# A change to a kernel

A Trainium2 kernel in raw Bass. Each change is traced through the code before it is run; then its result is given, and at the end why.

## The inputs

From the reference program:

~~~python
D_MODEL = 1024
BATCH = 1
SEQ = 1024
DEPTH = 1
MLA_HEADS = 8
MLA_Q_LORA = 256
MLA_KV_LORA = 128
MLA_NOPE_DIM = 64
MLA_ROPE_DIM = 32
MLA_V_DIM = 64
ROPE_THETA = 10000.0
Q_BLOCK = 128
SC_DIM = 256
SC_WIDTH = 3
SSD_HEADS = 4
SSD_HEAD_DIM = 64
SSD_GROUPS = 2
SSD_STATE = 128
SSD_CONV_WIDTH = 4
SSD_CHUNK = 128
FFN_DIM = 2816
FFN_CONV_WIDTH = 3
NORM_EPS = 1e-6
MLA_QK_DIM = MLA_NOPE_DIM + MLA_ROPE_DIM
MLA_OUT = MLA_HEADS * MLA_V_DIM
SSD_DIM = SSD_HEADS * SSD_HEAD_DIM
SSD_CONV_DIM = SSD_DIM + 2 * SSD_GROUPS * SSD_STATE
SSD_IN = SSD_DIM + SSD_CONV_DIM + SSD_HEADS
IN_WIDTHS = (MLA_Q_LORA, MLA_KV_LORA, MLA_ROPE_DIM, SC_DIM, SC_DIM, SC_DIM, SSD_IN)
IN_SPLITS = tuple(int(v) for v in np.cumsum(IN_WIDTHS)[:-1])
D_IN = sum(IN_WIDTHS)
D_MIX = MLA_OUT + SC_DIM + SSD_DIM
N_HEADS_A = 4
HEAD_DIM_A = 64
W_A = N_HEADS_A * 2 * HEAD_DIM_A
N_HEADS_B = 4
HEAD_DIM_B = D_MODEL // 8
W_B = N_HEADS_B * HEAD_DIM_B
CONV_W = 4
MLSTM_CHUNK = 64
EPS = 1e-6
def setup_inputs(seed=0):
    out = dict(first_inputs(seed))
    for name, value in second_inputs(seed + 1).items():
        if name != "x":
            out[name + "_2"] = value
    return out
def setup_inputs(seed=0):
    import zlib
    import numpy as np
    out = dict(_drawn_inputs(seed))
    spreads = {}
    factors = {'norm_ffn_pre': 2.82,
     'norm_ffn_post': 11.037,
     'mla_q_norm': 8.0,
     'mla_kv_norm': 8.0,
     'ssd_conv_b': 7.781,
     'ssd_dt_bias': 22.368,
     'ssd_norm': 30.112,
     'norm_a_2': 111.666,
     'norm_b_2': 96.828,
     'ssd_a_log': 8.0,
     'ffn_conv_b': 4.972,
     'norm_post_2': 13.955}
    for name, (base, spread) in spreads.items():
        noise = np.random.default_rng([zlib.crc32(name.encode()), seed]).standard_normal(out[name].shape)
        drawn = base * np.exp(spread * noise) if base else spread * noise
        out[name] = __import__('jax').numpy.asarray(drawn.astype(out[name].dtype))
    for name, factor in factors.items():
        out[name] = (out[name] * factor).astype(out[name].dtype)
    return out
~~~

## The kernel

This version passes the check below. Parts that the changes do not touch are left out, as marked.

~~~python
from contextlib import ExitStack, contextmanager
import numpy as np
import concourse.bass as bass
from concourse import mybir
ALU = mybir.AluOpType
ACT = mybir.ActivationFunctionType
AX = mybir.AxisListType
F32 = mybir.dt.float32
F32R = mybir.dt.float32r
BF16 = mybir.dt.bfloat16
I32 = mybir.dt.int32
P = 128
S = 1024
D = 1024
KT = D // P
TT = S // P
HALF = 512
MLA_HEADS, QK_DIM, NOPE, ROPE = 8, 96, 64, 32
FFN = 2816
FT = FFN // P
SSD_HEADS = 4
DIFF_HEADS = 4
ML_HEADS = 4
EPS = 1e-6
LAM_INIT = 0.8 - 0.6 * float(np.exp(-0.3 * 0))
ML_UNITS = 6
MLA_GROUPS = 2 + 2 * TT
STAGE_UNITS = [("in", 18), ("mla", 4), ("out", 2 * KT), ("ffn_first", 8),
               ("ffn", 6 * (FT // 2 - 2)), ("ffn_tail", 4), ("ffn_last", 8),
               ("diff_first", 8), ("diff", 1 + 4 * (DIFF_HEADS - 1)), ("mlstm", 5 + ML_UNITS * (ML_HEADS - 1)),
               ("merge", 3 * KT), ("out2", 2 * KT)]
# ... lines 32 to 38 stand in the diff
    for name, n in stages:
        out[name] = at
        at += n
    return out, at
UNIT0, UNITS = starts(STAGE_UNITS)
assert UNITS % 2 == 0
GROUP0, GROUPS = starts(STAGE_GROUPS)
DIFF_HALVES, ML_HALVES = 12, 14
STAGE_HALVES = [("diff", DIFF_HALVES * (DIFF_HEADS - 1) + 10), ("mlstm_first", 8),
                ("mlstm", ML_HALVES * (ML_HEADS - 1) + 6)]
HALF0, _ = starts(STAGE_HALVES)
NORMS = [("mix_pre", 1), ("q", 2), ("kv", 1), ("ssd", 2)]
POST_SQUARES = [("mix_post", 2 * KT), ("ffn_post", 2 * KT)]
SQUARE0, _ = starts(POST_SQUARES)
NORM_TILES0, _ = starts(NORMS)
NORM_INDEX = {name: i for i, (name, _) in enumerate(NORMS)}
SPLITS = [("mix_pre", 8), ("kv", 1), ("q", 2), ("mix", 2 * KT), ("y", 8),
          ("merged", 8)]
SPLIT0, _ = starts(SPLITS)
VECTORS = [("norm_mix_pre", 8), ("norm_mix_post", 8), ("norm_ffn_pre", 8), ("norm_ffn_post", 8),
           ("norm_pre_2", 8), ("mla_q_norm", 2), ("mla_kv_norm", 1),
           ("ssd_norm", 2), ("sc_conv", 2 * 3), ("ssd_conv", 6 * 5), ("dt_bias", 1), ("a_log", 1),
           ("ssd_d", 2), ("ffn_conv", FT * 2 * 4), ("gate_bias", 1), ("ml_conv", ML_HEADS * 2 * 4),
           ("norm_a", 4), ("norm_b", 4), ("inv_freq", 1), ("phase", 1), ("turn", 1), ("sign", 1),
           ("eps", 1), ("low_rows", 1)]
VEC0, NVEC = starts(VECTORS)
CONVOLVED = [0, 2, 4, 1, 3, 5]
OUT2_ORDER = [0, 1, 7, 2, 3, 4, 5, 6]
SQUARES = ["ident", "ones", "below", "rope_sum", "ahead"]
def program(nc, wts, x_in, pos, vec_in, sq_in, aug_in, lam_in, gain_in, y_out):
    spill = nc.dram_tensor("x_spill", (P, KT * S), F32).ap()
    with ExitStack() as ctx:
# ... lines 71 to 75 left out
        def sem(name):
            return ctx.enter_context(nc.semaphore(name))
        X = at("X", 0, [P, KT, S])
        RAW = at("RAW", 32, [P, KT, S])
# ... lines 80 to 84 left out
        SQ = at("SQ", 152, [P, 2, S])
# ... lines 86 to 144 left out
        DVT0 = SQ[:, 0, :]
        DV = at("DV", 20, [P, TT, P])
# ... lines 147 to 151 left out
        GR = at("GR", 156, [P, S], F32R)
        GROWS = [RAW[0:8, n, :] for n in (0, 1, 2, 3, 6, 7)]
        GHIGH = RAW[0:8, 1, :].bitcast(F32R)
# ... lines 155 to 161 left out
        MVT, MV = DVT, DV
# ... lines 163 to 181 left out
        PG = ctx.enter_context(nc.psum_tensor("PG", [P, 2, S], F32))
        PT = ctx.enter_context(nc.psum_tensor("PT", [P, 2, HALF], F32))
        PO = ctx.enter_context(nc.psum_tensor("PO", [P, 2, HALF], F32))
        POf = PO[:, :, :].rearrange("p a n -> p (a n)")
        PTf = PT[:, :, :].rearrange("p a n -> p (a n)")
# ... lines 187 to 191 left out
        g_ready = sem("g_ready")
        g_free = [sem("g_free0"), sem("g_free1")]
        dve_step = sem("dve_step")
# ... lines 195 to 206 left out
            "c_sq", "c_sum1", "c_root1", "c_x", "c_x2", "c_x2u", "c_root2", "c_n", "c_hi", "c_lo"))
        p_ready, p_free = sem("p_ready"), [sem("p_free0"), sem("p_free1")]
        in_act, ssd_scored = sem("in_act"), sem("ssd_scored")
        xbc_ready = sem("xbc_ready")
        rows_act, rows_dve = sem("rows_act"), sem("rows_dve")
        pos_in, tab_r, tab_sin = sem("pos_in"), sem("tab_r"), sem("tab_sin")
        tab_done = sem("tab_done")
        ssd_rows, sel_set = sem("ssd_rows"), sem("sel_set")
        dd_ready, e_ready = sem("dd_ready"), sem("e_ready")
        pp_ready, pv_used, ssd_x = sem("pp_ready"), sem("pv_used"), sem("ssd_x")
        ssd_acc, ssd_y = sem("ssd_acc"), sem("ssd_y")
        bt_turned, bt_kept, left_set, left_exp = (sem(n) for n in (
            "bt_turned", "bt_kept", "left_set", "left_exp"))
        xs_ready, state_sum, state_kept, cf_exp, cf_ready = (sem(n) for n in (
            "xs_ready", "state_sum", "state_kept", "cf_exp", "cf_ready"))
        krot_t, krot_kept, krot_done = sem("krot_t"), sem("krot_kept"), sem("krot_done")
        m_neg, m_exp, m_prob = sem("m_neg"), sem("m_exp"), sem("m_prob")
        t_ready = sem("t_ready")
        t_free = sem("t_free")
        pv_half, att_free = sem("pv_half"), sem("att_free")
        f_act, f_silu, f_prod, f_hi, f_lo = (sem(n) for n in (
            "f_act", "f_silu", "f_prod", "f_hi", "f_lo"))
        spilled, aug_set, aug_k, lam_loaded, lam_prod, lam_exp, lam_ready = (sem(n) for n in (
            "spilled", "aug_set", "aug_k", "lam_loaded", "lam_prod", "lam_exp", "lam_ready"))
        d_q, d_k, d_v, d_vop = (sem(n) for n in ("d_q", "d_k", "d_v", "d_vop"))
        d_scores, d_neg, d_exp, d_prob, d_tready, d_tfree, d_half = (sem(n) for n in (
            "d_scores", "d_neg", "d_exp", "d_prob", "d_tready", "d_tfree", "d_half"))
        hb_ready = sem("hb_ready")
        hb_free = [sem("hb_free0"), sem("hb_free1")]
# ... lines 236 to 241 stand in the diff
            "m_conv", "m_taps", "m_q", "m_v", "m_o", "m_vop", "m_scores"))
        m_rows = sem("m_rows")
        m_mn, m_me, m_dd, m_e, m_pp, m_used, m_abs, m_h, m_sq, m_root, m_y, m_den = (
            sem(n) for n in ("m_mn", "m_me", "m_dd", "m_e", "m_pp", "m_used", "m_abs",
                             "m_h", "m_sq", "m_root", "m_y", "m_den"))
        m_wide = sem("m_wide")
        g_sig, g_done = sem("g_sig"), sem("g_done")
        x_back, gain_in_place = sem("x_back"), sem("gain_in_place")
        o_ready, o_square, o_root, o_scaled, o_done = (sem(n) for n in (
            "o_ready", "o_square", "o_root", "o_scaled", "o_done"))
        xt_turned, xt_kept = sem("xt_turned"), sem("xt_kept")
        y_stored = sem("y_stored")
        PRIMED = {"pool": [m_rows],
                  "pe": [pv_half, d_half, m_used],
                  "act": [att_free, d_o, d_exp],
                  "dve": [hb_free[0], hb_free[1], sq_sum, m_h, m_y, d_y, m_pp, g_done, d_prob, m_prob]}
        def primed(eng, semaphore, value):
            eng.wait_ge(semaphore, value + 1)
        def v(name, k=0):
            return vec[:, VEC0[name] + k:VEC0[name] + k + 1]
        class Groups:
            done = g_ready
            def __init__(self, stage, i=0, stride=0, first=0):
                self.base, self.i, self.stride = GROUP0[stage] + first, i, stride
                assert stride % 2 == 0
            def slot(self, k):
                return (self.base + k) % 2
            def psum(self, k):
                return PG[:, self.slot(k), :]
            def before(self, pe, k):
                n = (self.base + k) // 2
                if n or not isinstance(self.i, int):
                    pe.wait_ge(g_free[self.slot(k)], self.i * (self.stride // 2) + n)
            def ready(self, eng, k):
                eng.wait_ge(g_ready, self.i * self.stride + (self.base + k + 1))
            def free(self, k):
                return g_free[self.slot(k)]
            def wait_free(self, eng, k):
                eng.wait_ge(g_free[self.slot(k)],
                            self.i * (self.stride // 2) + ((self.base + k) // 2 + 1))
# ... lines 282 to 296 left out
        class Wide:
# ... lines 298 to 301 left out
            def psum(self, k):
                return (PTf, POf)[k % 2]
            def before(self, pe, k):
                pe.wait_ge(p_free[k % 2], self.i * (self.stride // 2) + (self.base + k) // 2)
            def ready(self, eng, k):
                eng.wait_ge(p_ready, self.i * self.stride + (self.base + k + 1))
            def free(self, k):
                return p_free[k % 2]
            def wait_free(self, eng, k):
                eng.wait_ge(p_free[k % 2], self.i * (self.stride // 2) + ((self.base + k) // 2 + 1))
        DOWN = 8
        def down_bank(wide, g, k):
            def bank(m):
                return (wide, 2 * (m // 4) + m % 2) if m % 4 < 2 else (g, k + 2 * (m // 4) + m % 2)
            return bank
        def down_banks(i, behind=0):
            return down_bank(Wide(FFN_WIDE + 2 - 4 * behind, i, 4), Groups("ffn", i, 8, first=-8 * behind), 2)
        FFN_WIDE = 8
        DIFF_WIDE = FFN_WIDE + 2 + 4 * (FFN_PAIRS - 2)
        IN_DT, IN_Q, IN_KV, IN_Z, IN_SC = 0, 1, 3, 7, 12
        IN_XBC = (4, 5, 6, 9, 10, 11)
        def mixer_bank(j):
            return (j + 1) % 2 if j < 4 else j % 2
        def last_bank(n):
            return PG[:, Groups("ffn_last").slot(n), halves(n // 2)]
        def last_free(pe, n):
            g = Groups("ffn_last")
            if n < 4:
                g.before(pe, n % 2)
# ... lines 331 to 337 stand in the diff
            return PG[:, k % 2, halves(1)] if j % 2 else PT[:, k % 2, :]
        def chain_tn(j, k):
            if j % 2 == 0:
                return PT[:, k % 2, :]
            return T[:, 1, halves(1)] if k % 2 else PO[:, 1, :]
        def half_square(m):
            return PT[:, m % 2, :] if m < KT else T[:, 1, halves(m)]
        def unit_slot(stage, k):
            return (UNIT0[stage] + k) % 2
        NDONE = {"q": 2, "kv": 3, "ssd": 5}
        def diff_scores(t, c):
            at = c * HALF if t < 4 else 0
            return PG[:, 0, at:at + (t + 1) * P]
        def diff_neg(t, c):
            return t + 1 if t < 4 else 4 + 2 * (t - 4) + c + 1
        def mla_group(i, t, hh):
            return MLA_GROUPS * i + 2 + 2 * t + hh
        def mla_bank(t, hh, q):
            return 2 * t + hh if t < 4 else 8 + 4 * (t - 4) + 2 * hh + q
        def chunk(j):
            return slice(j * P, (j // 4 + 1) * HALF)
        def weighted(j, hh):
            return PP[:, hh, j % 2, (j % 4) * P:]
        def halves(m):
            return slice((m % 2) * HALF, (m % 2 + 1) * HALF)
        class Halves:
            def __init__(self, stage, i=0, stride=0):
                self.base, self.i, self.stride = HALF0[stage], i, stride
                assert stride % 2 == 0 and self.base % 2 == 0
            def bank(self, m):
                return PG[:, 1, halves(m)]
            def free(self, m):
                return hb_free[m % 2]
            def before(self, pe, m):
                primed(pe, hb_free[m % 2], self.i * (self.stride // 2) + (self.base + m) // 2)
            def ready(self, eng, m):
                eng.wait_ge(hb_ready, self.i * self.stride + (self.base + m + 1))
# ... lines 375 to 400 left out
        def _(pool):
            for semaphore in PRIMED["pool"]:
                pool.sem_inc(semaphore, 1)
            pool.memset(zero[:, :], 0.0).then_inc(zero_set, 1)
            pool.wait_ge(zero_set, 1)
            def split_part(i, n, q, reused=True):
# ... lines 407 to 414 left out
                pool.tensor_tensor(WL[:, slot, part], WR[:, slot, part], WH[:, slot, part].bitcast(F32),
                                   ALU.subtract).then_inc(w_split, 1)
# ... lines 417 to 474 left out
            def split_out2(n):
                u, raw, place = UNIT0["out2"] + n, WR[:, n % 2, :], UNIT0["out2"] + n - 1
                pool.wait_ge(w_loaded[n % 2], 16 * (u // 2) + 16)
                for q in range(2):
# ... lines 479 to 487 left out
                    pool.tensor_tensor(lo, raw[:, part], hi.bitcast(F32), ALU.subtract).then_inc(w_split, 1)
# ... lines 489 to 492 left out
        def _(pe):
            for semaphore in PRIMED["pe"]:
                pe.sem_inc(semaphore, 1)
# ... lines 496 to 516 left out
            def projection(stage, g, k, u, hi, lo, i=0, stride=0, between=lambda: None):
                slot = unit(stage, u, i, stride)
                g.before(pe, k)
                product(g.psum(k), [(slot, b, hi[:, b, :], lo[:, b, :]) for b in range(KT)],
                        w_used[1], (1, KT // 2), lambda: unit(stage, u, i, stride, 1), between).then_inc(g_ready, 1)
            def first_pair(stage, g, k, name, hi=HH, lo=HL):
                for b in range(KT):
                    pe.wait_ge(s_lo, SPLIT0[name] + b + 1)
                    w = slice(b * P, (b + 1) * P)
                    for n in range(2):
                        slot = unit(stage, n, q=b // (KT // 2))
                        if b == 0:
                            g.before(pe, k + n)
# ... lines 530 to 542 left out
                        if b == KT - 1:
                            m.then_inc(g_ready, 1)
# ... lines 545 to 603 left out
            def turn_tiles(g, src):
                for t in range(TT):
                    g.before(pe, t)
# ... lines 607 to 609 left out
                    m.then_inc(g_ready, 1)
            def wait_split(name):
                pe.wait_ge(s_lo, SPLIT0[name] + dict(SPLITS)[name])
            def turn(out, src, first=None):
                for t in range(TT):
                    m = pe.transpose(out[:, t * P:(t + 1) * P], src[:, t * P:(t + 1) * P], ident)
                    if first is not None and t == 0:
                        m.then_inc(first, 1)
                return m
            pe.wait_ge(consts_ready, 1)
            g = Groups("x")
            for t in range(TT):
                pe.wait_ge(x_loaded[t], 16)
                g.before(pe, t)
                turn(g.psum(t), RAW[:, t, :]).then_inc(g_ready, 1)
            norm("mix_pre")
            def mixer_rows(grp, hh, wide, k):
                pe.wait_ge(sel_set, 2 * grp + hh + 1)
                wide.before(pe, k)
# ... lines 629 to 632 left out
            def mixer_tokens(grp, wide, k):
                pe.wait_ge(xbc_ready, (1, 4)[grp])
                wide.before(pe, k)
                turn(wide.psum(k), XBC[:, grp, :]).then_inc(p_ready, 1)
# ... lines 637 to 642 left out
            def rope_rows(wide, k):
                wide.before(pe, k)
# ... lines 645 to 719 left out
            def beside(half):
# ... lines 721 to 725 left out
                elif half == 9:
                    pe.wait_ge(ssd_rows, 1)
                    turn(Wide(0).psum(0), DR).then_inc(p_ready, 1)
# ... lines 729 to 765 left out
            def keys(p, k):
                g.before(pe, k)
                product(g.psum(k), [(slot, p, KNH[:, 0, :], KNL[:, 0, :])],
                        w_used[1] if p == 0 else w_used[0] if p == 3 else None).then_inc(g_ready, 1)
            def token_values(p, k):
                g.before(pe, k)
# ... lines 772 to 776 left out
                m.then_inc(g_ready, 1)
# ... lines 778 to 783 left out
            def queries(i, hh):
                slot = unit("mla", 1 + i // 2, q=i % 2)
                k = MLA_GROUPS * i + hh
                g.before(pe, k)
                product(g.psum(k), [(slot, 4 * (i % 2) + 2 * hh + b, QNH[:, b, :], QNL[:, b, :])
                                    for b in range(2)],
                        None if hh else w_used[1 - i % 2]).then_inc(g_ready, 1)
# ... lines 791 to 793 left out
            for i in range(MLA_HEADS // 2):
                def scores(t, hh):
                    n = mla_group(i, t, hh)
                    g.before(pe, n)
# ... lines 798 to 803 left out
                    pe.matmul(g.psum(n)[:, t * P:(t + 1) * P], identb[:, :], aheadb[:, :],
                              start=False, stop=True).then_inc(g_ready, 1)
# ... lines 806 to 847 left out
            g.before(pe, 0)
            g.before(pe, 1)
            for m in half_pair("out", 0, [g.psum(n)[:, halves(0)] for n in range(2)], 0,
                               lambda b: pe.wait_ge(s_lo, SPLIT0["mix"] + b + 1)):
                m.then_inc(g_ready, 1)
            for n in range(2, KT):
                g.before(pe, n)
                half_unit("out", n, g.psum(n)[:, halves(0)], 0).then_inc(g_ready, 1)
            for n in range(KT):
                g.before(pe, KT + n)
                half_unit("out", KT + n, g.psum(KT + n)[:, halves(1)], 1,
                          (lambda b: pe.wait_ge(s_lo, SPLIT0["mix"] + KT + b + 1)) if n == 0 else lambda b: None,
                          {0: lambda: chain_sum(0), 3: lambda: chain_sums(0, 4, KT)}.get(n, lambda: None))\
                    .then_inc(g_ready, 1)
                if n == 2:
                    chain_sums(0, 0, 4)
            def prologue(stage, g, wide, j, early, middle, late):
                outs = [g.psum(0), g.psum(1), PTf, POf]
                for n in range(2):
                    g.before(pe, n)
                half_pair(stage, 0, [outs[n][:, halves(0)] for n in range(2)], 0,
                          lambda b: pe.wait_ge(c_lo, KT * j + (b + 1)), early)
                for n in (2, 3):
                    wide.before(pe, n - 2)
                    half_unit(stage, n, outs[n][:, halves(0)], 0, mid=middle if n == 2 else lambda: None)
                late()
                for m in half_pair(stage, 4, [outs[n][:, halves(1)] for n in range(2)], 1,
                                   lambda b: pe.wait_ge(c_lo, KT * (j + 1) + (b + 1))):
                    m.then_inc(g_ready, 1)
# ... lines 877 to 881 left out
            def down(banks, u, pair, i=0, stride=0):
                pe.wait_ge(f_lo, 2 * pair + 2)
                for m in range(DOWN):
# ... lines 885 to 887 left out
                    bank.before(pe, k)
# ... lines 889 to 892 left out
            def down_part(h, m, x):
                n = KT * h + m
                slot = unit("ffn_last", 4 * h + m // 2, q=m % 2)
# ... lines 896 to 908 left out
                if x == 1:
                    ins.then_inc(g_ready, 1)
            def last_downs():
                pe.wait_ge(f_lo, 2 * (FFN_PAIRS - 1))
                for m in range(4):
                    down_part(0, m, 0)
                pe.wait_ge(f_lo, 2 * FFN_PAIRS)
                for m in range(4):
                    down_part(0, m, 1)
                for m in range(4, KT):
                    for x in range(2):
                        down_part(0, m, x)
                for m in range(KT):
                    for x in range(2):
                        down_part(1, m, x)
                    if m == 0:
                        chain_sum(2)
                    if m in (3, 4):
                        chain_sums(2, 2 * m - 6, 2 * m - 4)
                    if m == 5:
                        chain_sums(2, 4, KT)
            prologue("ffn_first", Groups("ffn_first"), Wide(FFN_WIDE), 0, lambda: chain_sum(1), lambda: None,
                     lambda: chain_sums(1, 0, KT))
            with pe.Fori(0, FFN_PAIRS - 2) as i:
                g = Groups("ffn", i, 8)
                gate_up(g, 0, 0, i, 6)
                down(down_banks(i), 2, i, i, 6)
                gate_up(g, 6, 4, i, 6)
            for x in range(2):
                gate_up(Groups("ffn_tail"), 2 * x, 2 * x, stage="ffn_tail")
            last_downs()
            g = Groups("diff")
            prologue("diff_first", g, Wide(DIFF_WIDE), 2, lambda: None, lambda: chain_sum(3),
# ... lines 942 to 950 stand in the diff
            def fill(hb, stage, unit0, n, i, stride, m0=None):
                u, h, part = n // 4, (n // 2) % 2, n % 2
                slot = unit(stage, unit0 + u, i, stride, part)
                bank = n // 2 if m0 is None else m0 + h
                out = hb.bank(bank)
                if part == 0:
                    hb.before(pe, bank)
                cut = slice(h * HALF, (h + 1) * HALF)
                for b in range(part * KT // 2, (part + 1) * KT // 2):
                    w = slice(b * P, (b + 1) * P)
                    m = pe.matmul(out, WH[:, slot, w], HH[:, b, cut], start=b == 0, stop=False)
                    if b == 0 and h == 0:
                        m.then_inc(w_used[1], 1)
                    if b == KT // 2 and h == 1:
                        m.then_inc(w_used[0], 1)
                    pe.matmul(out, WH[:, slot, w], HL[:, b, cut], start=False, stop=False)
                    m = pe.matmul(out, WL[:, slot, w], HH[:, b, cut], start=False, stop=b == KT - 1)
                if part == 1:
                    m.then_inc(hb_ready, 1)
            def turn_halves(hb, m0, src, through=()):
                for m in (m0, m0 + 1):
                    hb.before(pe, m)
                    for b in range(4):
                        t = 4 * (m % 2) + b
                        ins = pe.transpose(hb.bank(m)[:, b * P:(b + 1) * P],
                                           src[:, t * P:(t + 1) * P], ident)
                        if m == m0 and b < len(through):
                            ins.then_inc(through[b], 1)
                    ins.then_inc(hb_ready, 1)
            def spread(hb, m0, lhs, rhs):
                for m in (m0, m0 + 1):
                    hb.before(pe, m)
                    pe.matmul(hb.bank(m), lhs, rhs[:, halves(m)], start=True, stop=True)\
                      .then_inc(hb_ready, 1)
            def diff_head(i, last=False):
                hb = Halves("diff", i, DIFF_HALVES)
                def next_head(n):
                    fill(hb, "diff", 1, n, i, 4)
                def scores(t, c):
                    before = 2 * t + c - (1 if 1 <= t < 4 else c if t == 0 else 0)
                    primed(pe, d_exp, i * (2 * TT) + before)
# ... lines 992 to 1008 left out
                def values(h):
                    pe.wait_ge(d_tfree, i * 12 + (4 if h == 0 else 12))
                    if h == 0:
                        pe.wait_ge(d_vop, i + 1)
                        primed(pe, d_o, i)
                    for j in range(4 * h + 4):
                        a = max(0, j * P - h * HALF)
                        m = pe.matmul(PO[:, h, a:HALF], DV[:, j, :], DPT[:, j, a:HALF],
# ... lines 1017 to 1051 left out
            pe.wait_ge(gate_rows, 1)
            turn_halves(hb, 4, GR[:, :].bitcast(F32))
            pe.wait_ge(m_sel, 1)
            spread(hb, 6, selM[:, 0, :], GR)
            def mlstm_head(i, last=False):
# ... lines 1057 to 1063 left out
                def spread_wide(n):
                    for h in range(2):
                        m = pe.matmul(PT[:, h, :], selM[:, n, :], GR[:, halves(h)], start=True, stop=True)
                    m.then_inc(m_wide, 1)
                def scores(j):
                    primed(pe, m_pp, i * TT + j)
                    for h in range(j // 4, 2):
                        a = max(h * HALF, j * P)
                        m = pe.matmul(PG[:, 0, a:(h + 1) * HALF], MK[:, j * P:(j + 1) * P],
# ... lines 1073 to 1129 left out
            def mixers(g, k, u, i=0, stride=0):
                for n in range(2):
                    slot = unit("merge", u, i, stride, n)
                    g.before(pe, k + n)
                    product(g.psum(k + n), [(slot, 4 * n + b, YH[:, 4 * n + b, :], YL[:, 4 * n + b, :])
                                            for b in range(4)], (w_used[1], w_used[0])[n])\
                        .then_inc(g_ready, 1)
# ... lines 1137 to 1142 left out
            g = Groups("merge_last")
# ... lines 1144 to 1153 left out
            def by_columns(t0, b, u, place, before=lambda t: None):
                for h in range(2):
                    unit("out2", u, q=h)
                    for t in range(t0, t0 + 4):
                        if h == 0:
                            before(t)
# ... lines 1160 to 1162 left out
            def by_tokens(t0, b, u, place, before=lambda t: None):
                unit("out2", u, q=1)
                for t in range(t0, t0 + 4):
                    before(t)
# ... lines 1167 to 1174 left out
            def merged_out(t):
                if t >= 2:
                    Groups("merge_last").wait_free(pe, t)
# ... lines 1178 to 1212 left out
        def _(act):
            for semaphore in PRIMED["act"]:
                act.sem_inc(semaphore, 1)
            step = Steps(act, act_step)
            def root(name, width):
                act.wait_ge(n_sq_used, NORM_TILES0[name] + dict(NORMS)[name])
                act.activation(RS[:, :], POf, ACT.Sqrt, bias=v("eps"), scale=1.0 / width)\
# ... lines 1220 to 1295 left out
            def in_root(name, width, out):
                act.wait_ge(n_sq_used, NORM_TILES0[name] + dict(NORMS)[name])
                act.activation(out, POf, ACT.Sqrt, bias=v("eps"), scale=1.0 / width).then_inc(n_root, 1)
# ... lines 1299 to 1389 left out
            act.activation(KR[64:128, :], POf[64:128, :], ACT.Copy).then_inc(Wide(6).free(1), 1)
            Wide(6).wait_free(act, 1)
            act.sem_inc(krot_kept, 1)
# ... lines 1393 to 1420 left out
            for i in range(MLA_HEADS // 2):
                def exp(t, hh):
# ... lines 1423 to 1428 left out
                    act.sem_inc(g.free(n), 1)
# ... lines 1430 to 1449 left out
                act.activation(RAW[:, i, :], POf, ACT.Copy).then_inc(att_free, 1)
# ... lines 1451 to 1516 left out
            def last_square(n):
                Groups("ffn_last").wait_free(act, n)
# ... lines 1519 to 1544 left out
            g = Groups("diff")
            g.ready(act, 0)
            gb = VEC0["gate_bias"]
            act.activation(GROWS[0], g.psum(0)[32:40, :], ACT.Identity,
                           bias=vec[32:40, gb:gb + 1]).then_inc(forget_in, 1)
            act.activation(GROWS[5], g.psum(0)[0:8, :], ACT.Identity, bias=vec[0:8, gb:gb + 1])\
# ... lines 1551 to 1553 left out
            act.dma_start(flat[0], GROWS[0][0:4, :]).then_inc(forget_flat, 16)
# ... lines 1555 to 1568 left out
            for at in (0, 4):
                act.dma_start(GROWS[2][at:at + 4, :], flat[0]).then_inc(forget_back, 16)
# ... lines 1571 to 1576 left out
            act.activation(DVT0, wide.psum(1), ACT.Copy).then_inc(d_v, 1)
            act.wait_ge(d_v, 1)
            act.sem_inc(wide.free(1), 1)
            g.ready(act, 2)
            act.activation(RAW[:, 4, :], g.psum(2), ACT.Silu).then_inc(g.free(2), 1)
            def diff_head(i, last=False):
                hb = Halves("diff", i, DIFF_HALVES)
# ... lines 1584 to 1601 left out
                def next_half(m):
# ... lines 1603 to 1610 left out
                    if m == 5:
                        hb.wait_free(act, 4)
                        hb.wait_free(act, 5)
                        act.sem_inc(m_v if last else d_v, 1)
# ... lines 1615 to 1629 left out
                act.activation(SQ[:, 0, :], POf, ACT.Square).then_inc(d_sq, 1)
                act.wait_ge(d_sq, i + 1)
                primed(act, d_y, i)
                act.activation(DO[:, :], POf, ACT.Copy).then_inc(d_o, 1)
                for m in (8, 9) if last else (10, 11):
# ... lines 1635 to 1638 left out
                    act.sem_inc(hb.free(m), 1)
# ... lines 1640 to 1651 left out
            for n in range(2):
                for b in (0, 1) if n == 0 else (2, 3):
                    hb = Halves("diff", DIFF_HEADS - 1, DIFF_HALVES)
# ... lines 1655 to 1663 left out
            act.sem_inc(m_o, 1)
            convolved(0)
            for m in (6, 7):
# ... lines 1667 to 1669 left out
                act.sem_inc(hb.free(m), 1)
            def mlstm_head(i, last=False):
                hb = Halves("mlstm", i, ML_HALVES)
                def next_half(m):
                    hb.ready(act, m)
                    cut, src = halves(m), hb.bank(m)
                    if m < 4:
# ... lines 1677 to 1680 left out
                        if m % 2:
                            hb.wait_free(act, m - 1)
                            hb.wait_free(act, m)
                            act.sem_inc(m_conv, 1)
# ... lines 1685 to 1690 left out
                    if m == 5:
                        hb.wait_free(act, m - 1)
                        hb.wait_free(act, m)
                        act.sem_inc(m_v, 1)
                def merge_gate(m):
# ... lines 1696 to 1698 left out
                    if m % 2:
                        hb.wait_free(act, m - 1)
                        hb.wait_free(act, m)
                        act.sem_inc(g_sig, 1)
                for j in range(TT):
# ... lines 1704 to 1713 left out
                    if j == 1:
                        act.wait_ge(m_den, i)
                        act.wait_ge(m_wide, 2 * i + 1)
                        act.activation(ME[:, :], PTf, ACT.Exp).then_inc(m_me, 1)
# ... lines 1718 to 1730 left out
                act.activation(MR[0][:, :], PTf, ACT.Abs).then_inc(m_abs, 1)
                if last:
                    merge_gate(2)
                else:
                    next_half(7)
                    act.wait_ge(m_wide, 2 * i + 2)
                    act.activation(MN[:, :], PTf, ACT.Copy).then_inc(m_mn, 2)
# ... lines 1738 to 1744 left out
                    act.sem_inc(m_vop, 1)
# ... lines 1746 to 1749 left out
                else:
# ... lines 1751 to 1755 left out
                    act.sem_inc(m_o, 1)
                primed(act, m_y, i)
                for m in (4, 5) if last else (12, 13):
# ... lines 1759 to 1762 left out
                    act.sem_inc(hb.free(m), 1)
# ... lines 1764 to 1766 left out
            def merge_gates(g, k, n, done):
                for x, buf in enumerate((MS, MS2)):
# ... lines 1769 to 1771 left out
                    act.sem_inc(g.free(k + x), 1)
# ... lines 1773 to 1782 left out
            act.wait_ge(g_ready, GROUPS)
# ... lines 1784 to 1806 left out
        def _(dve):
            for semaphore in PRIMED["dve"]:
                dve.sem_inc(semaphore, 1)
# ... lines 1810 to 1820 left out
            def norm_split(name, vname, src, lo):
                dve.wait_ge(n_sq_used, NORM_TILES0[name] + 1)
                split(name, lambda k, out: dve.scalar_tensor_tensor(
                    out, src(k), v(vname, k), POf, ALU.mult, ALU.mult), lo)
            def split(name, make, lo):
                t0, n = SPLIT0[name], dict(SPLITS)[name]
                def low(k):
                    dve.wait_ge(s_hi, t0 + k + 1)
                    if name == "mix":
                        cut = halves(k // KT)
                        dve.tensor_tensor(lo[:, k % KT, cut], RAW[:, k % KT, cut],
                                          HH[:, k % KT, cut].bitcast(F32), ALU.subtract)\
# ... lines 1833 to 1836 left out
                    dve.tensor_tensor(lo[:, k, :], raw, HI[name][:, k, :].bitcast(F32),
                                      ALU.subtract).then_inc(s_lo, 1)
                if make is None:
                    for k in range(n):
                        dve.sem_inc(s_raw, 1)
# ... lines 1842 to 1860 left out
            def chain_start(j, squares):
                primed(dve, sq_sum, squares)
                dve.sem_inc(c_sq, 1)
# ... lines 1864 to 1880 left out
            def chain_low(j, k):
                cut = halves(j)
                dve.wait_ge(c_hi, KT * j + (k + 1))
                dve.tensor_tensor(HL[:, k, cut], chain_tn(j, k), HH[:, k, cut].bitcast(F32),
                                  ALU.subtract).then_inc(c_lo, 1)
# ... lines 1886 to 1906 left out
            def softplus(rows, raw, bias, n_act):
# ... lines 1908 to 1920 left out
                step(dve.tensor_tensor(s, s, l, ALU.subtract))
# ... lines 1922 to 1925 left out
            def angles():
                step(dve.tensor_scalar(ANG, KK, v("inv_freq"), None, ALU.mult))
                step(dve.tensor_scalar(KK, ANG, 1.0 / (2 * np.pi), v("turn"), ALU.mult, ALU.add))
                step(dve.tensor_scalar(KK, KK, 12582912.0, None, ALU.add))
                step(dve.tensor_scalar(KK, KK, 12582912.0, None, ALU.subtract))
# ... lines 1931 to 1936 left out
            def table():
# ... lines 1938 to 1940 left out
                dve.sem_inc(tab_done, 1)
# ... lines 1942 to 1950 left out
            def high_and_low(rows, high, out):
                step(dve.tensor_copy(high, rows))
                return dve.scalar_tensor_tensor(out, high.bitcast(F32), v("low_rows")[0:8], rows,
                                                ALU.mult, ALU.add)
# ... lines 1955 to 1990 left out
            def tokens_set(grp, wide, k):
# ... lines 1992 to 2003 left out
                dve.sem_inc(wide.free(k), 1)
# ... lines 2005 to 2075 left out
            for k in range(3):
                dve.sem_inc(s_raw, 1)
# ... lines 2078 to 2116 left out
            dve.tensor_tensor(KNL[:, 0, :], RAW[:, 2, :], KNH[:, 0, :].bitcast(F32), ALU.subtract)\
# ... lines 2118 to 2121 left out
            def ssd_normed(k):
                dve.wait_ge(ssd_spread, 1)
                dve.scalar_tensor_tensor(RAW[:, 6 + k, :], YS[:, k, :], v("ssd_norm", k), POf,
                                         ALU.mult, ALU.mult).then_inc(n_done, 1)
            g = Groups("kv")
            for p in range(MLA_HEADS // 2):
# ... lines 2128 to 2131 left out
                if p < 2:
                    dve.wait_ge(s_hi, SPLIT0["q"] + p + 1)
                    dve.tensor_tensor(QNL[:, p, :], RAW[:, p, :], QNH[:, p, :].bitcast(F32), ALU.subtract)\
# ... lines 2135 to 2224 left out
            def low(pair, x, hi=GH, lo=GL):
                tile_no = 2 * pair + x
                dve.wait_ge(f_hi, tile_no + 1)
                dve.tensor_tensor(lo[:, x, :], PRD[:, :], hi[:, x, :].bitcast(F32),
                                  ALU.subtract).then_inc(f_lo, 1)
# ... lines 2230 to 2253 left out
            def accumulate_half(n):
                g = Groups("ffn_last")
# ... lines 2256 to 2265 left out
            for m in range(KT - 2, KT):
                Groups("ffn_last").wait_free(dve, m)
# ... lines 2268 to 2290 left out
            for m in range(2 * KT - 2, 2 * KT):
                Groups("ffn_last").wait_free(dve, m)
# ... lines 2293 to 2302 left out
            step(dve.memset(GR[:, :].bitcast(F32), 0.0))
# ... lines 2304 to 2308 left out
            step(dve.memset(DQ[:, :, :], 0.0))
            step(dve.memset(DK[:, :, :], 0.0))
            dve.sem_inc(aug_k, 1)
            dve.wait_ge(lam_exp, 1)
            step(dve.tensor_tensor(cols[:, 8:9], cols[:, 8:9], cols[:, 9:10], ALU.subtract))
            dve.tensor_scalar(cols[:, 14:15], cols[:, 8:9], LAM_INIT, -1.0, ALU.add, ALU.mult)\
               .then_inc(lam_ready, 1)
            dve.wait_ge(lam_ready, 1)
            g = Groups("diff")
            dve.wait_ge(forget_flat, 16)
            flat = [FLAT[:, n, :] for n in range(5)]
            step(dve.tensor_scalar(flat[0], flat[0], -1.0, None, ALU.mult))
            softplus(flat, None, None, 3)
            dve.tensor_scalar(flat[0], flat[0], -1.0, None, ALU.mult).then_inc(forget_made, 1)
            def slopes():
                step(dve.tensor_scalar(DK[64:66, 0, :], DK[64:66, 0, :], 0.25, None, ALU.mult))
                step(dve.tensor_scalar(DK[0:2, 1, :], DK[0:2, 1, :], 0.25, None, ALU.mult))
            g.wait_free(dve, 0)
            step(dve.memset(GROWS[1], 1.0))
            dve.wait_ge(aug_loaded, 64)
            slopes()
            dve.sem_inc(aug_set, 1)
            def gate_sums():
                dve.wait_ge(forget_back, 32)
                step(dve.tensor_tensor_scan(GROWS[3], GROWS[1], GROWS[2], 0.0,
                                            ALU.mult, ALU.add))
                step(dve.tensor_tensor(GROWS[5], GROWS[5], GROWS[3], ALU.subtract))
            def gate_scan():
                step(dve.tensor_tensor_scan(GROWS[4], GROWS[5], GROWS[5], 0.0,
# ... lines 2338 to 2348 stand in the diff
                    high, low = ((ident[:, x:x + 1] if isinstance(head, int) else ident[:, bass.ds(head + x, 1)])
                                 for x in (c, c + 4))
                    ins = dve.tensor_tensor(selM[:, n, :], high.to_broadcast([P, P]),
                                            low.to_broadcast([P, P]), ALU.add)
                    if n == 0:
                        step(ins)
                    else:
                        ins.then_inc(m_sel, 1)
            class DiffHead:
                def __init__(self, i, last=False):
                    self.i, self.last = i, last
                    self.hb = Halves("diff", i, DIFF_HALVES)
                def maxima(self, t):
                    i, b = self.i, 4 + 2 * (t % 2)
                    dve.wait_ge(d_scores, i * (2 * TT) + (2 * t + 2))
                    both = PG[:, 0, :].rearrange("p (c n) -> p c n", c=2)[:, :, 0:(t + 1) * P]
                    dve.reduce_max(cols[:, b:b + 2], both, AX.X, negate=True).then_inc(d_neg, 1)
                def maximum(self, t, c):
                    i, b = self.i, 4 + 2 * (t % 2) + c
                    dve.wait_ge(d_scores, i * (2 * TT) + (2 * t + c + 1))
                    dve.reduce_max(cols[:, b:b + 1], diff_scores(t, c), AX.X, negate=True)\
                       .then_inc(d_neg, 1)
                def normalise(self, t):
                    i, b = self.i, 10 + 2 * (t % 2)
                    n = (t + 1) * P
                    primed(dve, d_exp, i * (2 * TT) + (2 * t + 2))
                    primed(dve, d_prob, i * TT + t)
                    step(dve.reciprocal(cols[:, 2:4], cols[:, b:b + 2]))
                    step(dve.tensor_tensor(cols[:, 3:4], cols[:, 3:4], cols[:, 14:15], ALU.mult))
                    step(dve.tensor_scalar(DP[:, t % 2, 0, 0:n], DP[:, t % 2, 0, 0:n],
# ... lines 2379 to 2396 left out
                def next_operands(self):
                    i, hb = self.i, self.hb
                    dve.wait_ge(d_k, i + 2)
                    slopes()
                    hb.wait_free(dve, 0)
                    hb.wait_free(dve, 1)
                    step(dve.tensor_scalar(DQ[0:64, 0, :], NQ[0:64, :], 0.125, None, ALU.mult))
                    dve.tensor_scalar(DQ[64:128, 1, :], NQ[64:128, :], 0.125, None, ALU.mult).then_inc(d_q, 1)
                    primed(dve, d_half, 2 * i + 2)
                    turned_halves(hb, 8, DV)
                    dve.sem_inc(d_vop, 1)
                def root_half(self, h):
                    dve.wait_ge(d_root, 2 * self.i + (h + 1))
                    step(dve.reciprocal(RS[:, halves(h)], RS[:, halves(h)]))
                def output(self):
                    i = self.i
                    primed(dve, d_o, i + 1)
                    head = ((lambda n: slice(i + n, i + n + 1)) if self.last else
                            (lambda n: bass.ds(i + n, 1)))
                    step(dve.scalar_tensor_tensor(DO[:, :], DO[:, :], vec[:, head(VEC0["norm_a"])],
                                                  RS[:, :], ALU.mult, ALU.mult))
                    dve.scalar_tensor_tensor(RAW[:, head(0), :], DO[:, :], 1.0 - LAM_INIT,
                                             RAW[:, head(4), :], ALU.mult, ALU.mult).then_inc(d_y, 1)
            def turned_halves(hb, m0, out):
                for m in (m0, m0 + 1):
                    hb.ready(dve, m)
                    dve.tensor_copy(out[:, 4 * (m % 2):4 * (m % 2) + 4, :],
                                    hb.bank(m).rearrange("p (t n) -> p t n", t=4))\
                       .then_inc(hb.free(m), 1)
                hb.wait_free(dve, m0)
# ... lines 2427 to 2444 stand in the diff
                    head.tile(t)
                head.normalise(TT - 1)
                head.next_operands()
                follower = DiffHead(i + 1)
                follower.tile(0)
                head.root_half(0)
                follower.tile(1)
                head.root_half(1)
                follower.tile(2)
                head.output()
            head = DiffHead(DIFF_HEADS - 1, True)
            for t in range(ROTATED, TT):
                head.tile(t)
            head.normalise(TT - 1)
            def mlstm_taps(head, n):
                dve.wait_ge(m_conv, 2 * head + (n + 1))
                for d in (1, 2, 3):
                    c = VEC0["ml_conv"] + 4 * n + 3 - d
                    w = (vec[:, c:c + 1] if isinstance(head, int) else vec[:, bass.ds(8 * head + c, 1)])
                    ins = dve.scalar_tensor_tensor(MC[n][:, d:], MR[n][:, 0:S - d], w, MC[n][:, d:],
                                                   ALU.mult, ALU.add)
                    if d < 3:
                        step(ins)
                    else:
                        ins.then_inc(m_taps, 1)
            def exponents(head):
                dve.wait_ge(m_mn, 2 * head + 2)
                blocks = [x[:, :].rearrange("p (t n) -> p t n", t=TT) for x in (MX, MN)]
                acol = (ACOL[:, :, head:head + 1] if isinstance(head, int) else
                        ACOL[:, :, bass.ds(head, 1)])
# ... lines 2475 to 2480 left out
            dve.sem_inc(m_vop, 1)
# ... lines 2482 to 2491 left out
            class LstmHead:
# ... lines 2493 to 2496 left out
                def decayed(self, j):
# ... lines 2498 to 2502 left out
                    dve.scalar_tensor_tensor(MP[:, j % 2, j * P:], PG[:, 0, j * P:],
                                             float(P) ** -0.5, MD[:, j % 2, j * P:],
                                             ALU.mult, ALU.mult).then_inc(m_pp, 1)
                def decayed_rest(self):
                    i = self.i
                    for j in range(MERGED, TT):
                        self.decayed(j)
                        if not self.last:
                            if j == MERGED:
                                dve.wait_ge(m_wide, 2 * i + 1)
                                select(i + 1)
# ... lines 2514 to 2517 left out
                def hidden(self):
# ... lines 2519 to 2524 left out
                    step(dve.tensor_tensor(MH[:, :], POf, den[:, :], ALU.mult))
# ... lines 2526 to 2563 left out
            def merge_tile(g, k, n, tile_no):
# ... lines 2565 to 2571 left out
                dve.sem_inc(g.free(k + 1), 1)
# ... lines 2573 to 2578 left out
            def split_merged(k0, k1):
                t0 = SPLIT0["merged"]
                primed(dve, g_done, k1)
                for k in range(k0, k1):
                    dve.sem_inc(s_raw, 1)
                for k in range(k0, k1):
                    dve.wait_ge(s_hi, t0 + k + 1)
                    dve.tensor_tensor(HL[:, k, :], RAW[:, k, :], HH[:, k, :].bitcast(F32), ALU.subtract)\
                       .then_inc(s_lo, 1)
            dve.wait_ge(g_ready, GROUP0["merge_last"])
            split_merged(0, KT - 2)
            for n in range(2):
                merge_tile(Groups("merge_last"), 2 * n, n, KT - 2 + n)
# ... lines 2592 to 2688 left out
def _vectors(a):
# ... lines 2690 to 2725 left out
    put("turn", 0, np.full(32, 0.25, np.float32), 64)
# ... lines 2727 to 2764 left out
~~~

## The check

Each version is built for the chip and then run in the instruction-level simulator with its race detector on. The run must end, and the outputs must be finite and agree with the reference within bounds. A version can fail by a data race, a semaphore race, a deadlock, NaN or inf, wrong values, a read of memory that it has not written, or a refusal by the build. The simulator fills memory that was never written with NaN and refuses most reads of bytes that still belong to an earlier tile. The race detector takes semaphore waits and drains, with what follows from them, as order. Queue order serves between TensorE's matmuls and transposes, except in the row-tile case below; on another engine it does not order a compute instruction's write after an earlier compute instruction's read, whatever the distance. It also counts as data races, when nothing orders them, two engines on one PSUM bank and 32-partition quadrant, reads included; two matmuls from different row tiles of one tiling mode into one bank and quadrant; and two Pool instructions in which different Q7 cores both read or both write the same 16 partitions, the cores being counted from each operand's start partition. A wait on an engine's compute instruction covers its earlier compute instructions. Most reads of SBUF or PSUM bytes last written under another tensor's name are refused, padding included.

## Change 1, to the kernel above

~~~diff
--- before.py
+++ after.py
@@ -32,7 +32,7 @@
 FFN_PAIRS = FT // 2
 STAGE_GROUPS = [("x", TT), ("in", 18), ("kv", 8), ("mla", MLA_GROUPS * 4),
                 ("out", 2 * KT), ("ffn_first", 2), ("ffn", 8 * (FFN_PAIRS - 2)), ("ffn_tail", 4),
-                ("ffn_last", 2 * KT), ("diff", 4),
+                ("ffn_last", 2 * KT), ("diff", 3),
                 ("merge_first", 2), ("merge", 4 * (KT - 2)), ("merge_last", 4)]
 def starts(stages):
     at, out = 0, {}
@@ -236,6 +236,7 @@
         d_o, d_sq, d_root, d_y = (sem(n) for n in ("d_o", "d_sq", "d_root", "d_y"))
         aug_loaded = sem("aug_loaded")
         gate_rows, m_sel = sem("gate_rows"), sem("m_sel")
+        v_turned = sem("v_turned")
         forget_in, forget_flat, forget_made, forget_back = (sem(n) for n in (
             "forget_in", "forget_flat", "forget_made", "forget_back"))
         m_conv, m_taps, m_q, m_v, m_o, m_vop, m_scores = (sem(n) for n in (
@@ -331,7 +332,8 @@
             else:
                 g.wait_free(pe, n - 4)
         def token_bank(t):
-            return (PTf, POf, PG[:, 0, :], PG[:, 1, :])[t % 4]
+            g = Groups("merge_last")
+            return (PTf, POf, g.psum(2), g.psum(3))[t % 4]
         def chain_rs(j):
             return (PO[:, 0, :], PT[:, 1, :])[j % 2]
         def chain_t(j, k):
@@ -942,9 +944,8 @@
                      lambda: chain_sums(3, 0, KT))
             projection("diff", g, 2, 0, HH, HL)
             pe.wait_ge(d_v, 1)
-            g.before(pe, 3)
-            turn(g.psum(3), DVT0[:, :]).then_inc(g_ready, 1)
-            for k in (2, 3):
+            turn(POf, DVT0[:, :]).then_inc(v_turned, 1)
+            for k in (1, 2):
                 g.wait_free(pe, k)
             for k in range(2):
                 Wide(DIFF_WIDE).wait_free(pe, k)
@@ -2338,11 +2339,11 @@
                                             ALU.max, ALU.max))
             def gate_inputs():
                 step(high_and_low(GROWS[5], GHIGH, GR[64:72, :]))
-            def gate_maxima():
-                step(dve.scalar_tensor_tensor(GROWS[3], GROWS[3], -1.0, GROWS[4], ALU.mult, ALU.subtract))
-                step(dve.tensor_scalar(GROWS[4], GROWS[4], -1.0, None, ALU.mult))
-                step(high_and_low(GROWS[4], GHIGH, GR[0:8, :]))
-                high_and_low(GROWS[3], GHIGH, GR[32:40, :]).then_inc(gate_rows, 1)
+            def gate_maximum(n, row):
+                if n == 4:
+                    step(dve.scalar_tensor_tensor(GROWS[3], GROWS[3], -1.0, GROWS[4], ALU.mult, ALU.subtract))
+                    step(dve.tensor_scalar(GROWS[4], GROWS[4], -1.0, None, ALU.mult))
+                return high_and_low(GROWS[n], GHIGH, GR[row:row + 8, :])
             def select(head):
                 for n in range(2):
                     c = 32 * n
@@ -2427,18 +2428,16 @@
                 hb.wait_free(dve, m0 + 1)
             gate_sums()
             gate_scan()
-            g.ready(dve, 3)
-            dve.tensor_copy(DV[:, :, :], g.psum(3).rearrange("p (t n) -> p t n", t=TT))\
-               .then_inc(d_vop, 1)
-            dve.wait_ge(d_vop, 1)
-            dve.sem_inc(g.free(3), 1)
-            select(0)
+            gate_inputs()
             ROTATED = 3
             DiffHead(0).tile(0)
+            dve.wait_ge(v_turned, 1)
+            dve.tensor_copy(DV[:, :, :], POf.rearrange("p (t n) -> p t n", t=TT)).then_inc(d_vop, 1)
+            select(0)
             DiffHead(0).tile(1)
-            gate_inputs()
+            gate_maximum(4, 0)
             DiffHead(0).tile(2)
-            gate_maxima()
+            gate_maximum(3, 32).then_inc(gate_rows, 1)
             with step.loop(0, DIFF_HEADS - 1, 3 * TT + 2 + 1 + 3) as i:
                 head = DiffHead(i)
                 for t in range(ROTATED, TT):
~~~

### Trace

1. The hunks in order:
- `("diff", 4)` becomes `("diff", 3)`. Every group base after "diff" drops by one.
- New semaphore `v_turned`.
- `token_bank` takes entries 2 and 3 from `Groups("merge_last")` instead of fixed `PG[:, 0]` and `PG[:, 1]`.
- On PE, the turn of `DVT0` goes to `POf` with `v_turned`, without a `g.before`. The later group waits are for k = 1, 2.
- `gate_maxima` is replaced by `gate_maximum(n, row)`. The step on the `GR[0:8]` write goes away.
- On DVE, `gate_inputs` moves ahead of tile 0. The copy into `DV` now reads `POf` after tile 0, followed by `select(0)`. The two maxima are placed around tile 2.

2. Group arithmetic. MLA_GROUPS is 2 + 16 = 18 and FFN_PAIRS is 11. The base of "diff" is 8 + 18 + 8 + 72 + 16 + 2 + 72 + 4 + 16 = 216. "merge_first" moves from 220 to 219, "merge" from 222 to 221 and "merge_last" from 246 to 245. GROUPS is 249. Strides stay even, and the printed assertion concerns only the stride. Does an odd base break the counts? Index 219 has slot 1 and waits for `g_free[1]` at 109. The earlier odd indices 1..217 number 109. Index 220 waits for `g_free[0]` at 110, and the evens 0..218 number 110. A middle index, "merge" with i = 1, k = 4, is 221 + 8 + 4 = 233: the wait is 4 + 112 = 116, and the odd indices 1..231 number 116. The counts agree.

3. Removed group 3. It had one `g_ready` increment on PE and one `dve.sem_inc(g.free(3), 1)`. Both went, so g_ready and g_free[1] each lose one, in step with the bases. `dve.wait_ge(g_ready, GROUP0["merge_last"])` and `act.wait_ge(g_ready, GROUPS)` are computed from the table.

4. Before the diff heads, PE waits for k = 1: `g_free[1]` at 217//2 + 1 = 109, and for k = 2: `g_free[0]` at 218//2 + 1 = 110. These cover the last group uses of both PG slots before `diff_scores` takes slot 0 and `Halves` takes slot 1. k = 0 is covered by the count of slot 0.

5. token_bank. With base 245, `slot(2)` is 247 % 2 = 1 and `slot(3)` is 0. `merged_out` waits by `Groups("merge_last").wait_free(pe, t)` for t = 2 and 3: g_free[1] at 124 and g_free[0] at 125. Odd indices to 247 number 124 and evens to 248 number 125. Had the banks stayed fixed, the wait for t = 2 would guard the wrong slot. The new definition pairs bank and wait.

6. Does swapping the slots of "merge_first" expose the mLSTM's use of PG? Its first product now goes to slot 1, where `Halves.bank` lives, and g_free knows nothing of the halves. The ACT reads of halves 4 and 5 of the last head feed the root, then the y rows. `mixers` is printed whole: it runs n = 0 and 1 with no wait for YH or YL inside, so the wait for the y split has to precede the call, for all eight tiles because n = 1 reads tiles 4..7. Those last tiles come after the halves' root, so ACT's reads of slot 1 are behind the `mixers` products; the first merge product is no `mixers` call, and needs a wait of its own for halves 4 and 5, in omitted lines. The call itself and the wait stand in omitted lines; the printed shape of `mixers` leaves no partial wait that could serve it.

7. The turn into `POf`. Previous contents are `wide.psum(1)`, read by `act.activation(DVT0, wide.psum(1), ACT.Copy).then_inc(d_v, 1)`. PE executes `pe.wait_ge(d_v, 1)` first, and d_v is not primed, so the same wait closes both the read of `DVT0` after its write and the overwrite of `POf`. The chain's use of `PO[:, 1, :]` for chain 3 ended at `chain_low`, whose c_lo PE awaited inside the prologue before its half-1 products. Eight fp32 transposes of 128 columns fill two banks, four in each, and none crosses a bank.

8. Who touches PO between the turn and DVE's copy? The only visible PE writer in a diff head is `values(h)`. For h = 0 it waits `d_vop, i + 1`, that is 1 on the first head, and the copy itself carries `then_inc(d_vop, 1)`. h = 1 follows on PE's queue. ACT's `POf` reads for Square and Copy need the values. Thus no second engine is in either PO bank during the copy. The omitted lines of `diff_head` could hold other writers; the printed ones show none.

9. Circular wait? DVE does tile 0 first, needing d_scores 2. Head 0 scores go to PG slot 0 and need no `DV`. PE's first need of d_vop is `values(0)`, which also needs d_tfree 4, that is four tiles of turned probabilities, so it lies after tile 3. DVE issues the copy after tile 0. `v_turned` precedes every score on PE. No cycle.

10. The dropped `dve.wait_ge(d_vop, 1)` ordered the copy before `sem_inc` on a freed slot, which no longer exists. The next write of `DV` is in `next_operands`, after `primed(dve, d_half, 2 * i + 2)`.

11. `GHIGH` is `RAW[0:8, 1, :]`, the same bytes as `GROWS[1]`. Does the early `gate_inputs` clobber the ones still needed? `gate_sums` reads GROWS[1] in a stepped scan, and `gate_scan` uses rows 4 and 5. After them GROWS[1] has no reader. `GROWS[5]` is final after the stepped subtract in `gate_sums`. The write to `GR[64:72]` is stepped as before.

12. `gate_maximum(4, 0)`: row 3 is made from rows 3 and 4, row 4 is negated, GHIGH is copied from row 4, all stepped; the earlier GHIGH reader was stepped in `gate_inputs`. The final `scalar_tensor_tensor` into `GR[0:8]` is not stepped. It reads GHIGH, and `gate_maximum(3, 32)` then overwrites GHIGH. Queue order does not order that write after the read. Between them lies `tile(2)`. Its body is omitted, but the bare `normalise(TT - 1)` after the tile loop shows that a tile normalises its predecessor, so tile 2 runs `normalise(1)`. That contains `step(dve.reciprocal(...))`, and a wait on a later DVE compute instruction covers the earlier compute ones. This closes the overwrite.

13. `gate_maximum(3, 32)` skips the n == 4 branch, reads row 3, already final, and its last instruction carries gate_rows. PE's wait for gate_rows covers all three GR writes. The rows in RAW 3 and 6 survive tiles 1 and 2: `output`, which writes RAW, runs only inside the loop.

14. `select(0)` still increments m_sel once, and its first instruction is stepped. The step count before the loop changes by one. The loop body is untouched, so its stated 3 * TT + 2 + 1 + 3 is too. `GR` occupies 156–160 KiB and `DVT0` 152–156, so early GR writes do not meet PE's read of DVT0.

15. Weighing: no fault follows from the printed lines. The riskiest new access is the GHIGH overwrite in `gate_maximum(3, 32)`, closed by `step(dve.reciprocal(...))` in tile 2's normalise. Next is the first merge product in slot 1. The forecast is a pass.

Verdict before the run: it passes the check (chance of passing: 83 in 100).

### Result

The version passed the check. It also gave the right result on a Trainium2 chip.

## Why change 1 passed

A near version failed with a data race:

~~~text
PsumBankConflict: PSUM bank conflict (core 0): DVE READ(PG) and the earlier PE WRITE(PG) both use PSUM bank 0, partitions 0-31, and nothing orders them: the earlier instruction is PE instruction #8848 and engine DVE is only synchronized with PE instructions through #8839.
Prior Instruction I-6779 :  PE Matmult out=[dt.float32@PG_set:[[2048, 128], [1, 512]]] in=[dt.float32r@WH_54_set:[[2048, 128], [1, 512]], dt.float32r@HL_52_set+256:[[8192, 128], [1, 128]]] start_tensor_calc=False stop_tensor_calc=False tile_size=(128, 128) tile_position=(0, 0) 
[cut]
~~~

From that version to this one:

~~~diff
--- before.py
+++ after.py
@@ -333,5 +333,6 @@
                 g.wait_free(pe, n - 4)
         def token_bank(t):
-            return (PTf, POf, PG[:, 0, :], PG[:, 1, :])[t % 4]
+            g = Groups("merge_last")
+            return (PTf, POf, g.psum(2), g.psum(3))[t % 4]
         def chain_rs(j):
             return (PO[:, 0, :], PT[:, 1, :])[j % 2]
~~~

Dropping one "diff" group moves the base of "merge_last" from 246 to 245. Its group 2 is then index 247, in slot 1, and group 3 is index 248, in slot 0. `merged_out` still waits with `Groups("merge_last").wait_free(pe, t)`, so for t = 2 it waits on `g_free[1]` at 124, and for t = 3 on `g_free[0]` at 125. `token_bank` now takes `g.psum(2)` and `g.psum(3)`, so each token tile is written into the slot whose release was awaited.

The near version differs only in `token_bank`: the fixed `PG[:, 0, :]` for t = 2 was guarded by slot 1's release. Its message fits. The PE write goes to PG at offset 0 with 512 columns, and `HL_52_set+256` with 128 columns is token tile 2. The DVE read in bank 0 is likely `merge_tile` still reading group 3; the message does not name that line. Before the change base 246 put group 2 in slot 0, so the fixed banks matched.

The deciding rule, from the check and the PSUM page of the Trainium skill: two engines on one bank and quadrant need an order. That page reports it as a hardware error as well; the near version on a chip is not run.

The trace in hindsight. The forecast was right. Step 5 decided it: it recounts slots 1 and 0, the waits 124 and 125, and says fixed banks would let the wait guard "the wrong slot", which the near run then showed. The bases and the waits of steps 2 and 4 recount correctly.

Step 13 is false in "runs only inside the loop": the loop builds `DiffHead(i)` with `last=False`, yet `output` has a `self.last` branch, so it also serves the last head, after the loop. Its conclusion survives.

Step 15 ranks another write as riskiest; the near run points to step 5's pairing. Steps 6, 8, 9 and 12 lean on omitted lines (the `mixers` call, parts of `diff_head`, the body of `tile`). The clean run settles their doubts for the simulator.

To carry over. When a change removes an odd number of groups from a two-slot rotation, recompute the parity of every later stage and check that each hard-coded bank still matches the slot its wait releases.
